# A change to a kernel

A Trainium2 kernel in Tile. Each change is traced through the code before it is run; then its result is given, and at the end why.

## The inputs

From the reference program:

~~~python
D_MODEL = 1024
BATCH = 1
SEQ = 512
DEPTH = 2
GRID_W = 64
CTX_LEN = 256
N_MIXERS = 3
EPS = 1e-6
N_HEADS = 16
N_KV_HEADS = 4
HEAD_DIM = D_MODEL // N_HEADS
Q_PER_KV = N_HEADS // N_KV_HEADS
QKV_DIM = (N_HEADS + 2 * N_KV_HEADS) * HEAD_DIM
ROPE_THETA = 10000.0
Q_BLOCK = 128
POOL_WINDOWS = (2, 4, 8, 16)
POOL_GROUP = D_MODEL // len(POOL_WINDOWS)
SSM_D_INNER = 2 * D_MODEL
SSM_HEAD_DIM = 64
SSM_HEADS = SSM_D_INNER // SSM_HEAD_DIM
SSM_GROUPS = 4
SSM_HPG = SSM_HEADS // SSM_GROUPS
SSM_STATE = 128
SSM_CONV = 4
SSM_CHUNK = 128
SSM_GN = SSM_GROUPS * SSM_STATE
SSM_CONV_DIM = SSM_D_INNER + 2 * SSM_GN
SSM_IN_DIM = SSM_D_INNER + SSM_CONV_DIM + 2 * SSM_HEADS
DT_MIN = 0.001
DT_MAX = 0.1
MOE_GROUPS = 4
MOE_EXPERTS_PER_GROUP = 8
MOE_EXPERTS = MOE_GROUPS * MOE_EXPERTS_PER_GROUP
MOE_TOPK = 2
MOE_HIDDEN = 512
MOE_BLOCK = 256
N_ATTN_LAYERS = (DEPTH + 2) // N_MIXERS
N_POOL_LAYERS = (DEPTH + 1) // N_MIXERS
N_SSM_LAYERS = DEPTH // N_MIXERS
~~~

The reference program's inputs, by name, type and shape:

~~~text
x: float32 [1, 512, 1024]
c: float32 [1, 1024]
ctx: float32 [1, 256, 1024]
c_ctx: float32 [1024]
w_ada: float32 [2, 1024, 6144]
b_ada: float32 [2, 6144]
norm_mix_g: float32 [2, 1024]
norm_ffn_g: float32 [2, 1024]
final_norm_g: float32 [1024]
attn_w_qkv: float32 [1, 1024, 1536]
attn_w_o: float32 [1, 1024, 1024]
attn_q_norm_g: float32 [1, 64]
attn_k_norm_g: float32 [1, 64]
pool_w: float32 [1, 4, 256, 256]
pool_scale: float32 [1, 1024]
ssm_w_in: float32 [0, 1024, 5184]
ssm_conv_w: float32 [0, 4, 3072]
ssm_conv_b: float32 [0, 3072]
ssm_dt_bias: float32 [0, 2, 32]
ssm_a_log: float32 [0, 2, 32]
ssm_d: float32 [0, 2, 32]
ssm_norm_g: float32 [0, 2048]
ssm_w_out: float32 [0, 2048, 1024]
moe_w_router_group: float32 [2, 1024, 4]
moe_w_router_expert: float32 [2, 1024, 32]
moe_w_gate_up: float32 [2, 32, 1024, 1024]
moe_w_down: float32 [2, 32, 512, 1024]
~~~

## The kernel

This version passes the check below. Parts that the changes do not touch are left out, as marked.

~~~python
from collections import deque
from contextlib import ExitStack
import numpy as np
import concourse.bass as bass
import concourse.tile as tile
from concourse import bacc, mybir
from concourse.bass import ds
from concourse.bass_utils import run_bass_kernel_spmd
F32 = mybir.dt.float32
F32R = mybir.dt.float32r
BF16 = mybir.dt.bfloat16
I32 = mybir.dt.int32
# ... lines 13 to 16 left out
D = 1024
KD = D // 128
SEQ = 512
NT = SEQ // 128
CTX = 256
NC_ = CTX // 128
NKEY = SEQ + CTX
# ... lines 24 to 80 left out
class Stream:
# ... lines 82 to 86 left out
    def add(self, src, shape, key=None):
# ... lines 88 to 98 left out
    def get(self, *key):
        while True:
            for n, (k, t) in enumerate(self.ready):
                if not key or k == key:
                    del self.ready[n]
                    return t
            self.fill(max(self.limit, self.out + 1))
    def done(self, n=1):
        self.out -= n
        self.fill()
# ... lines 109 to 119 left out
    def tile(self, shape, dt, tag=None, name=None, bufs=None):
        tag = self.names.get(tag, tag)
        return self.pool.tile(shape, dt, tag=tag, name=name, bufs=self.bufs[tag])
# ... lines 123 to 126 left out
    def tile(self, shape, dt, tag=None, name=None, bufs=None):
        self.n[tag] += 1
        return self.tiles[tag][self.n[tag] % len(self.tiles[tag])]
class Kernel:
# ... lines 131 to 167 left out
        self.xt = [self.big([128, 2, D], F32, "x") for _ in range(2)]
        for j in range(NT):
            self.nc.sync.dma_start(self.x(j), self.a["x"][j * 128:(j + 1) * 128])
    def x(self, j):
        return self.xt[j // 2][:, j % 2]
    def load_consts(self):
# ... lines 174 to 193 left out
        self.cols = cp.tile([128, 144], F32, name="cols")
# ... lines 195 to 205 left out
    def plan_stream(self):
        a = self.a
        st = self.st = Stream(self.nc, self.s8)
# ... lines 209 to 266 left out
    def ada_begin(self, ps, i, b, tag="ada"):
# ... lines 268 to 270 left out
    def ada_part(self):
# ... lines 272 to 280 left out
        if self.ada_k == 4 * KD:
            self.ada_rows = self.sm.tile([128, 512], F32, name="ada_rows", bufs=1)
            nc.vector.tensor_copy(self.ada_rows, self.ada_ps)
    def ada_sums(self, i, b, other=()):
        nc = self.nc
        acc = self.big([128, 2048], F32, "acc")
        self.acc.append(acc)
        for k in range(KD):
            w = self.st.get("ada", i, b, k)
            for j in range(4):
                q = slice(j * 512, (j + 1) * 512)
                if k in other:
                    nc.scalar.activation(w[:, q] if k else acc[:, q], w[:, q], AF.Copy, scale=self.cond[:, k, 0:1])
# ... lines 294 to 299 left out
                if j == 3:
                    self.st.done()
                yield
    def ada_sums2(self, i, b):
        nc = self.nc
        acc = self.big([128, 2048], F32, "acc")
        self.acc.append(acc)
        for k in range(KD):
            w = self.st.get("ada", i, b, k)
            u, v = slice(0, ADA_CUT), slice(ADA_CUT, 2048)
            if k:
                nc.vector.scalar_tensor_tensor(acc[:, u], w[:, u], self.cond[:, k, 0:1], acc[:, u], op0=ALU.mult, op1=ALU.add)
                nc.scalar.activation(w[:, v], w[:, v], AF.Copy, scale=self.cond[:, k, 0:1])
                nc.gpsimd.tensor_tensor(acc[:, v], acc[:, v], w[:, v], op=ALU.add)
            else:
                nc.vector.tensor_scalar(acc[:, u], w[:, u], self.cond[:, k, 0:1], None, op0=ALU.mult)
                nc.scalar.activation(acc[:, v], w[:, v], AF.Copy, scale=self.cond[:, k, 0:1])
            self.st.done()
            yield
    def ada_total(self, i, b, no_dve=False):
# ... lines 320 to 325 left out
        rows = self.sm.tile([128, 512], F32, name="ada_rows", bufs=1)
        (nc.scalar.copy if no_dve else nc.vector.tensor_copy)(rows, p)
        return lambda: self.ada_place(i, b, rows, no_dve=no_dve)
    def ada_some(self, n):
        for _ in range(n):
            k = next(self.ada, None)
            if k is None:
                return
            if k == 0:
                self.ada_begin(self.ps, 0, 1)
# ... lines 336 to 343 left out
    def ada_place(self, i, b, rows, tag="tr", no_dve=False):
        nc = self.nc
        eng = nc.gpsimd if no_dve else nc.vector
        if b:
            q = slice(64 * (b - 1), 64 * b)
            eng.tensor_tensor(self.gates[q], self.gates[q], rows[q], op=ALU.add)
# ... lines 350 to 353 left out
        gains = {1: self.cols[:, 16 + 8 * i:24 + 8 * i], 4: self.cols[:, 32 + 8 * i:40 + 8 * i]}
        tv = lambda z: z.rearrange("p (j n) -> p n j", j=2)
        for m in (2 * b, 2 * b + 1):
            if m in (2, 5):
                continue
            for cond in range(2 if (i == 0 and m < 2) else 1):
                t = self.cp.tile([128, KD], F32, name=f"mod{i}{m}{cond}")
                j0 = 2 * (m % 2)
                bias = self.cols[:, 48 + 48 * i + 8 * m:56 + 48 * i + 8 * m]
# ... lines 363 to 366 left out
                eng.tensor_tensor(tv(t), src, tv(bias), op=ALU.add)
# ... lines 368 to 370 left out
    def row_bcast(self, bank, m, g, eng=None):
        nc = self.nc
        for h in range(2):
# ... lines 374 to 376 left out
            (nc.scalar.copy if eng is nc.scalar else nc.vector.tensor_copy)(g[:, h * 512:(h + 1) * 512], p)
    def rstd_steps(self, r, ss, first, name):
        nc, sm, n = self.nc, self.sm, r.shape[1]
        v, t = (sm.tile([128, n], F32, name=name + z) for z in "vt")
        nc.vector.scalar_tensor_tensor(v, ss, 1.0 / D, first, op0=ALU.mult, op1=ALU.add)
        nc.scalar.activation(r, v, AF.Sqrt)
        yield
        nc.vector.reciprocal(r, r)
        nc.vector.tensor_mul(t, r, r)
        nc.vector.tensor_mul(t, t, v)
        nc.vector.tensor_scalar(t, t, -0.5, 1.5, op0=ALU.mult, op1=ALU.add)
        nc.vector.tensor_mul(r, r, t)
        yield
    def rstd_of(self, ss, n, d, name, fill=None):
        nc, sm = self.nc, self.sm
        v = sm.tile([128, n], F32, name=name + "v")
        nc.vector.tensor_scalar(v, ss, 1.0 / d, EPS, op0=ALU.mult, op1=ALU.add)
        r = sm.tile([128, n], F32, name=name + "r")
# ... lines 395 to 398 left out
        t = sm.tile([128, n], F32, name=name + "t")
# ... lines 400 to 404 left out
    def sumsq(self, xs, outs):
        nc = self.nc
        ss = self.sm.tile([128, len(xs)], F32, name="ss")
        for j, x in enumerate(xs):
            junk = outs[j]
            if j % 2 == 0:
                nc.scalar.activation(junk, x, AF.Square, accum_out=ss[:, j:j + 1])
            else:
                nc.vector.scalar_tensor_tensor(junk, x, 1.0, x, op0=ALU.mult, op1=ALU.mult, accum_out=ss[:, j:j + 1])
        return ss
    def big(self, shape, dt, name):
        return self.s8.tile(shape, dt, tag="s8", name=name)
    def split(self, w, hi, lo, eng=None):
        self.nc.scalar.activation(hi, w, AF.Copy)
        (eng or self.nc.vector).tensor_tensor(lo, w, hi.bitcast(F32), op=ALU.subtract)
    def weight_parts(self, *key, engs=(None,)):
        whl, steps = {}, []
        def step(h, k):
            if k == 0:
                w = self.st.get(*key, h)
                for part in range(2):
                    whl[part, h] = self.big([128, 4, 512], F32R, "whl")
                whl[h] = w
            self.split(whl[h][:, k], whl[0, h][:, k], whl[1, h][:, k], engs[k % len(engs)])
            if k == 3:
                self.st.done()
        return whl, deque(lambda h=h, k=k: step(h, k) for h in range(2) for k in range(4))
    def matmul3(self, p, lhs, whl, ks=range(KD), half=None):
        for k in ks:
            if half and k == KD // 2:
                half()
            for n, (pa, pb) in enumerate(((0, 0), (0, 1), (1, 0))):
                self.nc.tensor.matmul(p, lhs(pa, k), whl[pb, k // 4][:, k % 4], start=(k + n == 0), stop=(k == KD - 1 and n == 2))
    def attention_layer(self, sa):
# ... lines 439 to 443 left out
        self.ps = Banks(pool(sa, "psA", 1, space=PSUM), {"o": 1, "ada": 1}, {"lg": "ada"})
# ... lines 445 to 448 left out
        with ExitStack() as s2:
            self.pp = pool(s2, "P", 2)
            self.attend()
    def project(self, s1):
        nc, a, st, pool, sm, ps, ps3 = self.nc, self.a, self.st, self.pool, self.sm, self.ps, self.ps3
        ap = self.ap
        tp = pool(s1, "tmpA", 1)
        rest = self.big([128, 6 * NT * HD + 256], F32, "rest")
# ... lines 457 to 465 left out
        self.ada_begin(ps, 0, 0)
        st.fill(KD + 2)
        self.load_x()
        st.limit = 3
# ... lines 470 to 476 left out
        xn = [self.big([128, 2, D], F32, "xn") for _ in range(3)]
        xnj = lambda j: xn[j // 2][:, j % 2]
        def square(js, n, eng, ss):
            x, o = self.xc[:, js[n] - NT] if js[n] >= NT else self.x(js[n]), xnj(js[n])
            if eng is nc.scalar:
                nc.scalar.activation(o, x, AF.Square, accum_out=ss[:, n:n + 1])
            else:
                nc.vector.scalar_tensor_tensor(o, x, 1.0, x, op0=ALU.mult, op1=ALU.mult, accum_out=ss[:, n:n + 1])
        def scale(js, n, eng, r):
            x, o = self.xc[:, js[n] - NT] if js[n] >= NT else self.x(js[n]), xnj(js[n])
            if eng is nc.scalar:
                nc.scalar.activation(o, x, AF.Copy, scale=r[:, n:n + 1])
            else:
                eng.tensor_scalar(o, x, r[:, n:n + 1], 0.0, op0=ALU.mult, op1=ALU.add)
        js = (4, 5)
        ss = sm.tile([128, 2], F32, name="ss2")
        square(js, 0, nc.scalar, ss)
        square(js, 1, nc.vector, ss)
        r = self.rstd_of(ss, 2, D, "n2")
        scale(js, 0, nc.vector, r)
        scale(js, 1, nc.scalar, r)
        hT, ph = {}, {}
        def h_turn(cond, k):
# ... lines 500 to 502 left out
            else:
                if k % 2 == 0:
                    ph["c"] = ps3.tile([128, 512], F32, tag="mm", name="ph") if k < 6 else ps.tile([128, 512], F32, tag="o", name="ph")
# ... lines 506 to 509 left out
        def h_make(cond, k):
            tg = f"q{k % 3 + 1}"
            h32 = tp.tile([128, 512], F32, tag=tg, bufs=2, name="h32")
            if cond == 0:
                if k % 4 == 0:
                    for part in range(2):
                        hT[part, k // 4] = self.big([128, 4, SEQ], F32R, "hT")
# ... lines 517 to 520 left out
            for z in range(1 + cond):
                A, B = (self.AB[0, m, cond][:, k + z:k + z + 1] for m in (1, 0))
                nc.scalar.activation(h32[:, z * w:(z + 1) * w], ph.pop((cond, k + z)), AF.Identity, bias=B, scale=A)
            nc.vector.tensor_copy(hi, h32)
            (nc.vector if k % 4 < 2 else nc.gpsimd).tensor_tensor(lo, h32, hi.bitcast(F32), op=ALU.subtract)
        for k in range(KD):
            h_turn(1, k)
        for _ in range(4 * KD):
# ... lines 529 to 531 left out
        ss = sm.tile([128, NT], F32, name="ss4")
        for _ in range(4):
            work.popleft()()
        self.ada_end()
        for part in range(2):
            hT[part, 2] = self.big([128, KD, CTX], F32R, "hTc")
        for z in range(4):
            h_make(1, 2 * z)
            for _ in range((0, 1, 1, 2)[z]):
                work.popleft()()
            if z >= 2:
                square(js, 2 * z - 4, nc.scalar, ss)
                square(js, 2 * z - 3, nc.vector, ss)
        r = self.rstd_of(ss, NT, D, "n4")
        for j, eng in enumerate((nc.scalar, nc.gpsimd, nc.vector, nc.gpsimd)):
            scale(js, j, eng, r)
        heads = lambda z: z.rearrange("p (h d) -> p h d", d=HD)
        def product(ch, j, whl, half=None):
            p = self.ps3.tile([128, 512], F32, tag="mm", name="pmm")
            if j < NT:
                self.matmul3(p, lambda z, k: hT[z, k // 4][:, k % 4, j * 128:(j + 1) * 128], whl, half=half)
            else:
                self.matmul3(p, lambda z, k: hT[z, 2][:, k, (j - NT) * 128:(j - NT + 1) * 128], whl, half=half)
            return p
        def turned(ch, j, p, meanwhile):
            nh, tab = (8, tabs["q"]) if ch < 2 else (NKV, tabs["k"])
            w = nh * HD
            sq = tp.tile([128, 512], F32, tag="q2", name="sq", bufs=2)
            nc.scalar.activation(sq[:, :w], p[:, :w], AF.Square)
            placed()
            if self.v is None:
                self.v = self.big([128, NT + NC_, NKV * HD], F32, "v")
            if ch == 2:
                nc.scalar.activation(self.v[:, j], p[:, 256:512], AF.Copy)
            ss = sm.tile([128, nh], F32, name=f"ssh{nh}")
            nc.vector.tensor_reduce(ss, heads(sq[:, :w]), axis=AX, op=ALU.add)
            r = self.rstd_of(ss, nh, HD, f"h{nh}", meanwhile)
# ... lines 569 to 580 left out
        def parted(ch, j, q3, q2, eng=nc.vector):
            if q2 is not None:
                q = q3 if eng is nc.vector else rest[:, 128:128 + 8 * HD].rearrange("p (h d) -> p h d", d=HD)
                eng.tensor_tensor(q, q3, q2, op=ALU.add)
                q3 = q
            hl = ap.tile([128, 8, 2, HD], F32R, name="hl")
            if eng is nc.gpsimd:
                eng.tensor_copy(hl[:, :, 0], q3)
                eng.tensor_tensor(hl[:, :, 1], q3, hl[:, :, 0].bitcast(F32), op=ALU.subtract)
            elif ch < 2:
                self.split(q3, hl[:, :, 0], hl[:, :, 1])
            else:
                self.split(q3[:, :, None, :].to_broadcast([128, NKV, 2, HD]), hl[:, :NKV], hl[:, NKV:])
            return ch, j, hl
        def place(ch, j, hl):
            tok = slice(j * 128, (j + 1) * 128)
            if self.kT is None:
                self.kT = [self.big([128, 2, NKEY], F32R, "kT") for _ in range(4)]
            if ch < 2 and j == 0:
                self.qT[ch] = [self.big([128, 4, SEQ], F32R, "qT") for _ in range(2)]
            for h4 in range(2):
# ... lines 602 to 604 left out
                if ch < 2:
                    later.append((self.qT[ch][h4][:, :, tok], pt.rearrange("p (h t) -> p h t", h=4)))
                else:
                    for kp in range(2):
                        later.append((self.kT[2 * kp + h4][:, :, tok],
                                      pt[:, kp * 256:(kp + 1) * 256].rearrange("p (h t) -> p h t", h=2)))
        later = []
        def placed():
            while later:
                nc.scalar.activation(*later.pop(0), AF.Copy)
        def make_tabs():
            nc.gpsimd.tensor_copy(self.tri_b, rest[:, :128])
            p = ps3.tile([128, 512], F32, tag="tr", name="pc")
            nc.tensor.transpose(p[:, :48], rows1, self.ident[:48, :48])
            nc.vector.tensor_copy(self.cols[:, 96:], p[:, :48])
# ... lines 620 to 628 left out
        def others(n, work):
            def meanwhile():
                if n - 2 in P2:
                    P3[n - 2] = parted(*P2.pop(n - 2))
# ... lines 633 to 648 left out
        for n, (ch, j) in enumerate(seq):
# ... lines 650 to 653 left out
            half = {1: lambda: chunks((3, 4, 5), range(3))}.get(n)
            P1[n] = ch, j, product(ch, j, whl, half)
# ... lines 656 to 665 left out
        hl = parted(*P2.pop(N - 1), nc.gpsimd)
        self.last = lambda: (place(*hl), placed())
        nc.scalar.activation(sm.tile([128, 1], F32, name="warm", bufs=1), self.ones[:, 0:1], AF.Exp)
        self.ada_some(ADA_FIRST)
    def attend(self):
        nc, st, sm, ps, ps3 = self.nc, self.st, self.sm, self.ps, self.ps3
        NK = NT + NC_
        steps = [(kp, qt, gp, kvl) for kp in range(2) for qt in range(NT) for gp in range(2) for kvl in range(2)]
        P, pT, o, S, mx, total, R, over = {}, {}, {}, {}, {}, {}, {}, []
        def scores(n):
            kp, qt, gp, kvl = steps[n]
            P[n] = self.pp.tile([128, 2, NKEY], F32, name="P")
            for g in range(2):
                s = S[n, g] = ps3.tile([128, 1024], F32, tag="S", name="S")
                for n0, n1 in ((0, 512), (512, NKEY)):
                    for part in range(2):
                        nc.tensor.matmul(s[:, n0:n1], self.qT[kp][kvl][:, 2 * gp + g, qt * 128:(qt + 1) * 128],
                                         self.kT[2 * kp + part][:, kvl, n0:n1], start=(part == 0), stop=(part == 1))
                m = mx[n, g] = sm.tile([128, 1], F32, name="mx", bufs=4)
                nc.vector.tensor_reduce(m, s[:, :NKEY], axis=AX, op=ALU.max, negate=True)
        def expo(n):
            _, _, gp, kvl = steps[n]
            if n % 4 == 0:
                total[n // 4] = sm.tile([128, 4, 2], F32, name="total")
            for g in range(2):
                nc.scalar.activation(P[n][:, g], S.pop((n, g))[:, :NKEY], AF.Exp, bias=mx[n, g],
                                     accum_out=total[n // 4][:, 2 * gp + g, kvl:kvl + 1])
        def turn(n, c2):
            if c2 == 0:
                pT[n] = self.big([128, NK, 256], F32, "pT")
            pt = ps3.tile([128, 2, 256], F32, tag="PT", name="PT")
            for cc in range(2):
                for g in range(2):
                    c = 2 * c2 + cc
                    nc.tensor.transpose(pt[:, cc, g * 128:(g + 1) * 128], P[n][:, g, c * 128:(c + 1) * 128], self.ident)
            return pT[n][:, 2 * c2:2 * c2 + 2], pt
        def values(n, cs):
            kp, qt, gp, _ = steps[n]
            if gp == 0 and cs[0] == 0:
                o[n // 4] = ps.tile([128, 512], F32, tag=("o", "ada")[n // 4 % 2], name="o")
# ... lines 706 to 710 left out
            if gp == 1 and cs[-1] == NK - 1:
                over.append(n // 4)
# ... lines 713 to 718 left out
        def inverse(q):
            s = total.pop(q)
            nc.vector.reciprocal(s, s)
            t = self.ap.tile([128, 2, 512], F32, tag="hl", name="on") if q < 7 else self.pp.tile([128, 2, NKEY], F32, name="P")[:, :, :512]
            nc.gpsimd.tensor_copy(t[:, 0].rearrange("p (g e d) -> p g e d", g=4, e=2), s[:, :, :, None].to_broadcast([128, 4, 2, HD]))
            R[q] = t
        def turn_inverse(q):
            t = R[q]
            r = ps.tile([128, 512], F32, tag=("ada", "o")[q % 2], name="r")
# ... lines 728 to 730 left out
        self.ssh = [sm.tile([128, NT], F32, name=f"ssx{h}", bufs=1) for h in range(2)]
        def half_square(j):
            o = self.ap.tile([128, 2, 512], F32, tag="hl", name="ot")
            nc.scalar.activation(o[:, 0], self.x(j)[:, :512], AF.Square, accum_out=self.ssh[0][:, j:j + 1])
        N = len(steps)
        sums = self.ada_sums2(0, 2), self.ada_sums2(1, 0), self.ada_sums(1, 1, (1,))
        out = {}
        for n in range(N + 3):
            if n < N:
                if n % 8 == 0:
                    self.ohl[n // 16, n // 8 % 2] = self.big([128, 2, 4, SEQ // 2], F32R, "ohl")
# ... lines 742 to 744 left out
            if 0 < n <= N:
                d = [turn(n - 1, c2) for c2 in range(2)]
                nc.scalar.activation(*d[0], AF.Copy)
                nc.vector.tensor_copy(*d[1])
            if n < N:
                expo(n)
                for _ in range(int(n not in ADA_REST) if n < 24 else 1 + n % 2):
                    next(sums[n // 12])
# ... lines 753 to 769 left out
            if N - 9 < n < N:
                st.limit = 2
# ... lines 772 to 789 left out
            if n >= N:
                self.out_add(0, n - N, out.pop(n - N))
                half_square(n - N)
                for _ in range(4):
                    if work:
                        work.popleft()()
                for _ in range(ADA_LAST[n - N]):
                    next(sums[2])
        nc.scalar.activation(sm.tile([128, 1], F32, name="warm", bufs=1), self.ones[:, 0:1], AF.Sqrt)
        st.fill(8)
        self.out_add(0, 3, out.pop(3))
        half_square(3)
        self.w2, self.sums = w2, sums[2]
    def norm_attended(self):
        nc, st, sm, mp, pm, w2 = self.nc, self.st, self.sm, self.mp, self.pm, self.w2
# ... lines 805 to 808 left out
        def turn(j, h):
# ... lines 810 to 813 left out
            t[j, h] = mp.tile([128, 512], F32, tag="scat" if n % 3 else "aT", name="xT", bufs=2 if n % 3 else 1)
            n += 1
            nc.scalar.copy(t[j, h], p)
        def add(j, p):
            sl = slice(512, 1024)
            u = mp.tile([128, 512], F32, name="act")
            nc.vector.tensor_mul(u, p, self.gw[:, 0, sl])
            nc.vector.tensor_tensor(self.x(j)[:, sl], self.x(j)[:, sl], u, op=ALU.add)
            u = mp.tile([128, 512], F32, name="act")
            nc.scalar.activation(u, self.x(j)[:, sl], AF.Square, accum_out=self.ssh[1][:, j:j + 1])
        def norm(j, fill=None):
            ss = sm.tile([128, 1], F32, name="ss1")
            nc.vector.tensor_add(ss, self.ssh[0][:, j:j + 1], self.ssh[1][:, j:j + 1])
            r.append(self.rstd_of(ss, 1, D, f"n1{j}", fill))
        OH = mp.tile([128, NT, 256], F32R, name="OH")
        banks, hl = {}, {}
        low = lambda j, k: self.norm_low(j, r[j], *hl[j], k)
        def zeros(k, tag):
            banks[k] = pm.tile([128, 512], F32, tag=tag, name="pga")
            nc.tensor.matmul(banks[k], self.tri_b[:, 0:1].to_broadcast([128, 128]), self.ones_b[:, 0:1].to_broadcast([128, 512]),
                             start=True, stop=False)
        def gather(k, js, parts=range(2)):
            for z in range(2):
                for j in js:
                    for part in parts:
                        nc.tensor.matmul(banks[k][:, z * 256:(z + 1) * 256],
                                         self.parts[part][j // 2][:, j % 2, (k + z) * 128:(k + z + 1) * 128], OH[:, j], start=False,
                                         stop=(z == 1 and j == NT - 1 and part == 1))
        def product(j, ks, p):
            self.matmul3(p, lambda z, k: self.ohl[k // 4, j // 2][:, z, k % 4, j % 2 * 128:(j % 2 + 1) * 128], w2, ks)
        for j in range(NT):
            p = pm.tile([128, 512], F32, tag="gu"[j % 2], name="po")
# ... lines 846 to 855 left out
            if j > 1:
                self.choose(slice(0, 2) if j == 2 else slice(2, 3))
            product(j, range(cut, KD), p)
            add(j, p)
            if j == 1:
                st.fill(10)
            if j < NT - 1:
                norm(j, (lambda: low(j - 1, 0)) if j else None)
                if j:
                    low(j - 1, 1)
            for _ in range(ADA_LAST[3 + j]):
                next(self.sums)
        st.fill(12)
# ... lines 869 to 877 left out
        norm(3, lambda: low(2, 0))
# ... lines 879 to 881 left out
        low(2, 1)
        self.one_hot_tile(OH, 0, 2)
        self.add_shift(3, r[3])
        self.choose(slice(3, 4))
# ... lines 886 to 891 left out
        low(3, 0)
# ... lines 893 to 896 left out
        low(3, 1)
        self.spread_two()
        xe = self.big([128, KD, 256], F32, "xe")
# ... lines 900 to 913 left out
    def prepare_out(self):
        self.gw = self.big([128, 2, D], F32, "gw")
        self.row_spread(0, self.gw[:, 0])
        self.nc.sync.dma_start(self.gw[:, 1, :NWR], self.a["w_router"][0])
    def row_spread(self, n, to):
        self.nc.sync.dma_start(to, bass.AP(tensor=self.row.tensor, offset=self.row.offset + n * D, ap=[[0, 128], [1, D]]))
# ... lines 920 to 925 left out
    def out_add(self, n, j, p):
        nc = self.nc
        sl = slice(n * 512, (n + 1) * 512)
# ... lines 929 to 931 left out
    def router(self, i, dst):
# ... lines 933 to 946 left out
        self.bw = self.sm.tile([128, NG + NE], F32, name="bw", bufs=1)
# ... lines 948 to 950 left out
    def norm_begin(self):
        self.parts = [[], []]
        self.L = self.sm.tile([128, NT, NG + NE], F32, name="L", bufs=1)
        self.lg = self.bank("lg")
    def norm_high(self, j, r):
        if j % 2 == 0:
            for z in range(2):
                self.parts[z].append(self.big([128, 2, D], F32R, "xnp"))
        hi, lo = (self.parts[z][j // 2][:, j % 2] for z in range(2))
        self.nc.scalar.activation(in_two(hi), by_two(self.x(j)), AF.Copy, scale=r)
        return hi, lo
    def norm_low(self, j, r, hi, lo, k):
        self.nc.vector.scalar_tensor_tensor(in_two(lo)[:, :, k], by_two(self.x(j))[:, :, k], r, in_two(hi.bitcast(F32))[:, :, k],
                                            op0=ALU.mult, op1=ALU.subtract)
    def split_norm(self, j, r, y=None):
        nc = self.nc
        hi, lo = self.norm_high(j, r)
        if y is None:
            for k in range(2):
                self.norm_low(j, r, hi, lo, k)
        else:
            nc.scalar.activation(in_two(y), by_two(self.x(j)), AF.Copy, scale=r)
            nc.gpsimd.tensor_tensor(lo, y, hi.bitcast(F32), op=ALU.subtract)
# ... lines 974 to 981 left out
    def route_begin(self):
        mp = self.mp
        t = lambda shape, name, dt=F32: mp.tile([128] + shape, dt, name="r_" + name)
# ... lines 985 to 993 left out
        self.pr = self.pm.tile([128, 512], F32, tag="t", name="pr")
# ... lines 995 to 1029 left out
    def rank(self, js):
# ... lines 1031 to 1035 left out
        q = slice(js.start, js.stop)
# ... lines 1037 to 1044 left out
    def spread_two(self):
        for c in range(2):
            self.spread(self.oh[c], self.oh8[c], slice(0, NT))
    def route(self):
        self.route_begin()
        self.choose(slice(0, NT))
# ... lines 1051 to 1053 left out
    def shares(self):
        nc, mp, v = self.nc, self.mp, self.nc.vector
        t = lambda shape, name, dt=F32: mp.tile([128] + shape, dt, name="r_" + name)
        G, top = self.L[:, :, 0:NG], self.top
        pg = t([NT, NG], "pg")
        v.tensor_tensor(pg, G, self.m4[:, :, None].to_broadcast([128, NT, NG]), op=ALU.subtract)
# ... lines 1060 to 1074 left out
        v.tensor_tensor(whl[:, 1], w, whl[:, 0].bitcast(F32), op=ALU.subtract)
        return whl
    def slots(self):
        nc, mp, pm, v = self.nc, self.mp, self.pm, self.nc.vector
        t = lambda shape, name, dt=F32: mp.tile([128] + shape, dt, name="r_" + name)
# ... lines 1080 to 1082 left out
        pw = pm.tile([128, 512], F32, tag="c", name="pw")
        tmp = t([NT, NE], "tmp")
        for c in range(2):
# ... lines 1086 to 1088 left out
            ro = mp.tile([128, NT, 128], F32R, tag="scat", name="ro", bufs=2)
# ... lines 1090 to 1101 left out
        for e in range(2):
            q = slice(64 * e, 64 * e + 64)
            v.tensor_copy(self.sinv[q], sl[q, 0, e::2])
            v.tensor_tensor(self.sw[q], sl[q, 1, e::2], sl[q, 2, e::2], op=ALU.add)
    def gather(self, i, k, OH, n, xe):
        nc, pm = self.nc, self.pm
        p = pm.tile([128, 512], F32, tag="t" if k % 2 else "ga", name="pga")
        z = 0
        for j in range(NT):
            for part in range(2):
                nc.tensor.matmul(p[:, :n], self.parts[part][j // 2][:, j % 2, k * 128:(k + 1) * 128], OH[:, j], start=(z == 0),
# ... lines 1113 to 1115 left out
    def modulated(self, i, k, p, xe):
# ... lines 1117 to 1120 left out
        else:
            nc.scalar.activation(xe, p, AF.Identity, bias=B[:, k:k + 1], scale=A[:, k:k + 1])
    def up(self, xe, off, weights, after=lambda k: None):
        nc, mp, pm = self.nc, self.mp, self.pm
        pg = pm.tile([128, 512], F32, tag="g", name="pgate")
        pu = pm.tile([128, 512], F32, tag="u", name="pup")
# ... lines 1127 to 1133 left out
        act = mp.tile([128, 512], F32, name="act")
# ... lines 1135 to 1137 left out
    def turn_act(self, act):
        nc, mp, pm = self.nc, self.mp, self.pm
        pt = pm.tile([128, 512], F32, tag="g", name="paT")
        for j in range(4):
            nc.tensor.transpose(pt[:, j * 128:(j + 1) * 128], act[:, j * 128:(j + 1) * 128], self.ident)
        aT = mp.tile([128, 4, 128], F32, name="aT")
        nc.scalar.activation(aT.rearrange("p a b -> p (a b)"), pt, AF.Copy)
        return aT
    def down(self, aT, weights, w, gf, after=lambda k: None):
        nc, mp, pm = self.nc, self.mp, self.pm
        py = [pm.tile([128, 512], F32, tag="y", name="py") for _ in range(2)]
        for j in range(4):
            wd = weights(j)
            for h in range(2):
                for e in range(2):
                    nc.tensor.matmul(py[h][64 * e:64 * e + 64], aT[:, j, 64 * e:64 * e + 64], wd[e][:, h * 512:(h + 1) * 512],
                                     start=(j == 0), stop=(j == 3), tile_position=(0, 64 * e))
            after(j)
        y = self.big([128, 2, D], F32R, "y")
        y = [y[:, :, h * 512:(h + 1) * 512] for h in range(2)]
        for h in range(2):
            self.gated(py[h], w, gf, h, y[h])
        for h in range(2):
            nc.vector.tensor_tensor(y[h][:, 1], py[h], y[h][:, 0].bitcast(F32), op=ALU.subtract)
        return y
    def gated(self, py, w, gf, h, y):
        nc = self.nc
        nc.vector.scalar_tensor_tensor(py, py, w, gf[:, h * 512:(h + 1) * 512], op0=ALU.mult, op1=ALU.mult)
        nc.scalar.activation(y[:, 0], py, AF.Copy)
    def scatter(self, inv):
        P = self.mp.tile([128, SEQ], F32R, name="scat", bufs=2)
        self.nc.vector.tensor_scalar(P, self.iota, inv, None, op0=ALU.is_equal)
        return P
    def combine(self, P, y, h, tags=("c",)):
        nc, pm = self.nc, self.pm
        def unit(j):
            p = pm.tile([128, 512], F32, tag=tags[j % len(tags)], name="pc")
            for part in range(2):
                nc.tensor.matmul(p, P[:, j * 128:(j + 1) * 128], y[:, part], start=(part == 0), stop=(part == 1))
            xs = self.x(j)[:, h * 512:(h + 1) * 512]
            nc.vector.tensor_add(xs, xs, p)
# ... lines 1179 to 1230 stand in the diff
    def overflow(self, i, gf):
        nc, tc, mp, a = self.nc, self.tc, self.mp, self.a
        rko = mp.tile([128, NT, NE], F32, name="r_tmp")
        banks, self.pm = self.pm, Fixed(self.pm)
        pm = self.pm
        wts = self.big([128, 2, D], F32, "wo")
        nc.vector.tensor_copy(rko, self.rk)
        n = nc.values_load(self.fullest[0:1, 0:1], min_val=0, max_val=SEQ, skip_runtime_bounds_check_because="a count of tokens")
        with tc.For_i(CAP, n, CAP):
            nc.vector.tensor_scalar(rko, rko, -float(CAP), None, op0=ALU.add)
            whl = self.shares()
            with tc.For_i(0, NPAIR, 1) as p:
                rp = mp.tile([128, NT, 2], F32, name="rp")
                nc.vector.tensor_copy(rp, rko[:, :, ds(2 * p, 2)])
                wp = mp.tile([128, NT, 8], F32R, name="wp")
                tw = mp.tile([128, 2, NT, 2], F32, name="tw")
                for z in range(2):
                    for c in range(2):
                        nc.vector.tensor_tensor(tw[:, c], self.oh[c][:, :, ds(2 * p, 2)],
                                                whl[:, z, c].bitcast(F32)[:, :, None].to_broadcast([128, NT, 2]), op=ALU.mult)
                    nc.vector.tensor_tensor(wp[:, :, 2 * z:2 * z + 2], tw[:, 0], tw[:, 1], op=ALU.add)
                nc.vector.tensor_copy(wp[:, :, 4:8], self.tcol[:, :, None].to_broadcast([128, NT, 4]))
                OH = mp.tile([128, NT, 128], F32R, tag="scat", name="OHo", bufs=2)
                for j in range(NT):
                    nc.vector.tensor_tensor(OH[:, j].rearrange("p (e s) -> p e s", e=2),
                                            self.iota[:, None, 0:CAP].to_broadcast([128, 2, CAP]),
                                            rp[:, j, :, None].to_broadcast([128, 2, CAP]), op=ALU.is_equal)
                pw = pm.tile([128, 512], F32, tag="t", name="pwo")
                for j in range(NT):
                    nc.tensor.matmul(pw[:, 0:8], OH[:, j], wp[:, j], start=(j == 0), stop=(j == NT - 1))
                s = mp.tile([128, 8], F32, name="so")
                nc.vector.tensor_copy(s, pw[:, 0:8])
                w = mp.tile([128, 1], F32, name="wo")
                for e in range(2):
                    q = slice(64 * e, 64 * e + 64)
# ... lines 1266 to 1269 left out
                def load(name, k):
                    q = slice(k // 2 * 256, (k // 2 + 1) * 256)
# ... lines 1272 to 1274 left out
                y = self.down(self.turn_act(act), lambda k: load("moe_w_down", k), w, gf)
                P = self.scatter(s[:, 4:5])
                for h in range(2):
                    for unit in self.combine(P, y[h], h):
                        unit()
        self.pm = banks
# ... lines 1281 to 1284 left out
    def one_hot(self, g):
        OH = self.mp.tile([128, NT, 256], F32R, name="OH")
# ... lines 1287 to 1289 left out
    def moe(self, i, late, then=lambda: None, first=None, later=iter(())):
        nc, st = self.nc, self.st
        gf = self.fw[:, 0]
        xe, OH = ({0: first}, {}) if first is not None else ({}, {0: self.one_hot(0)})
        def gather(g, k):
            if k == 0:
                xe[g] = self.big([128, KD, 256], F32, "xe")
            self.gather(i, k, OH[g], 256, xe[g][:, k])
        self.overflow(i, gf)
        early = self.slots()
        st.fill(RING + 2)
        hold, comb = {}, []
        def up_weights(p, k):
            if p in ENDS:
                t = st.get()
                return t[:, 0], t[:, 1]
            if k % 2 == 0:
                hold[0] = [st.get(), st.get()]
            return hold[0][0][:, k % 2], hold[0][1][:, k % 2]
        def down_weights(k):
            if k % 2 == 0:
                hold[0] = [st.get(), st.get()]
            return hold[0][0][:, k % 2], hold[0][1][:, k % 2]
        def used(p, k):
            if p == 0:
                next(early, None)
                if k in (4, 6):
                    next(later, None)
            if p in ENDS:
                st.done()
            elif k % 2:
                st.done(2)
        for k in range(KD if first is None else 0):
            gather(0, k)
        st.limit -= 2
        for p in range(NPAIR):
# ... lines 1326 to 1329 left out
            for _ in early:
# ... lines 1331 to 1340 left out
            aT = self.turn_act(act)
            for unit in turns or comb[6:]:
                unit()
            if p in (NPAIR - 3, NPAIR - 2):
                next(late, None)
            w, inv = self.sw[:, p:p + 1], self.sinv[:, p:p + 1]
            if p == NPAIR - 1:
                nc.scalar.activation(self.sm.tile([128, 1], F32, name="warm", bufs=1), self.rk[:, 0, 0:1], AF.Sqrt)
                return self.last_down(aT, w, gf, inv, then)
            y = self.down(aT, down_weights, w, gf, lambda k: k % 2 and st.done(2))
            P = self.scatter(inv)
            comb = [unit for h in range(2) for unit in self.combine(P, y[h], h)]
    def prepare_pool(self):
        nc, a = self.nc, self.a
        gw = self.gw = self.big([128, 2, D], F32, "gw")
        pw = self.pw = self.big([128, 8, 256], F32, "pw")
# ... lines 1357 to 1367 left out
    def scaled(self, norms, outs):
        nc = self.nc
        engs = nc.vector, None, nc.vector, nc.gpsimd
        for j, r in norms:
            if engs[j] is None:
                nc.scalar.activation(outs[j], self.x(j), AF.Copy, scale=r)
            else:
                engs[j].tensor_scalar(outs[j], self.x(j), r, 0.0, op0=ALU.mult, op1=ALU.add)
    def pool_layer(self, norms):
        nc, mp, pm, st, sm, pw = self.nc, self.mp, self.pm, self.st, self.sm, self.pw
        xn = [self.big([128, 2, D], F32, "xn") for _ in range(2)]
        xnj = [xn[j // 2][:, j % 2] for j in range(NT)]
        self.ada_begin(pm, 1, 2, "ga")
        def ada(n):
            for _ in range(4 * n):
# ... lines 1383 to 1387 left out
        def turned(k):
            ab = self.big([128, 3, SEQ + 2 * PAD], F32, "pab")
# ... lines 1390 to 1392 left out
            p = pm.tile([128, 512], F32, tag=("y", "c")[k // 2 % 2], name="pt")
            for j in range(NT):
                nc.tensor.transpose(p[:, j * 128:(j + 1) * 128], xnj[j][:, k * 128:(k + 1) * 128], self.ident)
            nc.scalar.activation(h[:, PAD:PAD + SEQ], p, AF.Identity, bias=B[:, k:k + 1], scale=A[:, k:k + 1])
            return ab
        cur, diff = {}, {}
        def sums(k, ab, eng):
            g = k // 2
            h, c, other = (ab[:, z] for z in range(3))
            eng.tensor_tensor(c[:, 1:], h[:, 1:], h[:, :-1], op=ALU.add)
            w, lo, hi = 2, 1, SEQ + 2 * PAD
            while w < WINDOWS[g]:
                o = w // 2
                eng.tensor_tensor(other[:, lo + o:hi - o], c[:, lo:hi - 2 * o], c[:, lo + 2 * o:hi], op=ALU.add)
                c, other, w, lo, hi = other, c, 2 * w, lo + o, hi - o
            for e, t0 in ((0, PAD), (8, PAD + SEQ - 8)):
                eng.tensor_tensor(c[:, t0:t0 + 8], c[:, t0:t0 + 8], self.edge[:, 16 * g + e:16 * g + e + 8], op=ALU.mult)
            cur[k] = c, other
        def less(k, ab):
            q = slice(PAD, PAD + SEQ)
            c, diff[k] = cur.pop(k)
            nc.vector.scalar_tensor_tensor(diff[k][:, q], c[:, q], 1.0 / WINDOWS[k // 2], ab[:, 0, q], op0=ALU.mult,
                                           op1=ALU.subtract)
        def project(g):
            ps = []
            for jj in range(2):
                p = pm.tile([128, 2, 256], F32, tag=(("g", "u"), ("y", "t"))[g % 2][jj], name="pp")
                for j in range(2):
                    for z in range(2):
                        nc.tensor.matmul(p[:, j], diff[2 * g + z][:, PAD + (2 * jj + j) * 128:PAD + (2 * jj + j + 1) * 128],
                                         pw[:, 2 * g + z], start=(z == 0), stop=(z == 1))
                ps.append(p)
            return g, ps
        ss = sm.tile([128, NT, 4], F32, name="ss16")
        def added(g, ps):
            q = slice(g * 256, (g + 1) * 256)
            for jj in range(2):
                xs = self.xt[jj][:, :, q]
                nc.vector.tensor_add(xs, xs, ps[jj])
                for j in (2 * jj, 2 * jj + 1):
                    junk = mp.tile([128, 256], F32, name="act")
                    nc.scalar.activation(junk, self.x(j)[:, q], AF.Square, accum_out=ss[:, j, g:g + 1])
        xT = []
        def turn(k, tag, eng):
            if not xT:
                xT.extend(self.big([128, 4, 512], F32, "xT") for _ in range(2))
            p = pm.tile([128, 512], F32, tag=tag, name="pb")
            for j in range(NT):
                nc.tensor.transpose(p[:, j * 128:(j + 1) * 128], self.x(j)[:, k * 128:(k + 1) * 128], self.ident)
            (nc.scalar.copy if eng is nc.scalar else nc.vector.tensor_copy)(xT[k // 4][:, k % 4], p)
# ... lines 1443 to 1451 left out
        sums(7, ab[7], nc.gpsimd)
        sums(5, ab[5], nc.gpsimd)
        for k in (0, 1):
            sums(k, ab[k], nc.vector)
# ... lines 1456 to 1460 left out
        sums(3, ab[3], nc.gpsimd)
        sums(6, ab[6], nc.vector)
        less(6, ab.pop(6))
        less(7, ab.pop(7))
        added(*p0)
# ... lines 1466 to 1468 left out
        sums(4, ab[4], nc.vector)
        less(4, ab.pop(4))
        less(5, ab.pop(5))
        added(*p3)
        p2 = project(2)
        sums(2, ab[2], nc.vector)
# ... lines 1475 to 1478 left out
        added(*p2)
# ... lines 1480 to 1482 left out
        added(*p1)
# ... lines 1484 to 1488 left out
        turn(4, "y", nc.vector)
        turn(5, "c", nc.scalar)
        logits(0, 1, 6, 7)
        st4 = sm.tile([128, NT], F32, name="ss4")
        nc.vector.tensor_reduce(st4, ss, axis=AX, op=ALU.add)
        r = self.rstd_of(st4, NT, D, "n4")
        y = []
        def parted(j):
            if j % 2 == 0:
                y.append(self.big([128, 2, D], F32, "y"))
            self.split_norm(j, r[:, j:j + 1], y[j // 2][:, j % 2])
        parted(0)
        turn(2, "y", nc.vector)
        turn(3, "c", nc.scalar)
        logits(4, 5, 2, 3)
        for j in range(NT):
            self.add_shift(j, r[:, j:j + 1])
        st.fill(RING + 1)
        for j in range(1, NT):
            parted(j)
        self.fw = self.gw
        self.row_bcast(self.bank, 5, self.fw[:, 0], nc.scalar)
    def row_load(self, name, rows):
        for h in range(2):
            self.nc.sync.dma_start(rows(h), self.a[name].rearrange("(h n) -> h n", h=2)[h:h + 1])
    def prepare_final(self):
        self.gn = self.big([128, D], F32, "gn")
        self.row_load("final_norm_g", lambda h: self.gates[32 * h:32 * h + 1])
        yield
        self.row_bcast(self.bank, 2, self.gn)
    def gained(self):
        self.xg = [self.big([128, 512], F32, "xg") for _ in range(NT)]
        for j in range(NT):
            self.nc.gpsimd.tensor_tensor(self.xg[j], self.x(j)[:, :512], self.gn[:, :512], op=ALU.mult)
# ... lines 1523 to 1533 stand in the diff
         "norm_mix_g": f("norm_mix_g"), "norm_ffn_g": f("norm_ffn_g"), "final_norm_g": f("final_norm_g"),
         "attn_w_qkv": f("attn_w_qkv")[0], "attn_q_norm_g": f("attn_q_norm_g")[0], "attn_k_norm_g": f("attn_k_norm_g")[0],
         "pool_w": f("pool_w")[0], "pool_scale": f("pool_scale")[0],
         "moe_w_gate_up": f("moe_w_gate_up"), "moe_w_down": f("moe_w_down")}
    wo = f("attn_w_o")[0].reshape(2, 2, QPK, HD, D).transpose(1, 3, 0, 2, 4)
    a["attn_w_o"] = np.ascontiguousarray(wo.reshape(128, KD, D))
    wr = np.zeros((2, 128, NWR), np.float32)
    wk = wr[:, :, :KD * (NG + NE)].reshape(2, 128, KD, NG + NE)
    wk[..., :NG] = f("moe_w_router_group").reshape(2, KD, 128, NG).transpose(0, 2, 1, 3)
    wk[..., NG:] = f("moe_w_router_expert").reshape(2, KD, 128, NE).transpose(0, 2, 1, 3)
    wr[:, :, :KD * (NG + NE)] = wk.reshape(2, 128, -1)
    a["w_router"] = wr
    a["consts"] = make_consts()
    return a
def program(a, stop=None):
    nc = bacc.Bacc("TRN2", target_bir_lowering=False, num_devices=1)
    aps = {n: nc.dram_tensor(f"in_{n}_dram", v.shape, mybir.dt.from_np(v.dtype), kind="ExternalInput").ap() for n, v in a.items()}
    out = nc.dram_tensor("out_0_dram", (SEQ, D), F32, kind="ExternalOutput").ap()
    with tile.TileContext(nc) as tc:
        Kernel(tc, aps, out, stop).build()
    return nc
def kernel(**inputs):
    a = lay_out(inputs)
    nc = program(a)
    r = run_bass_kernel_spmd(nc, [{f"in_{n}_dram": v for n, v in a.items()}], core_ids=[0])
    return r.results[0]["out_0_dram"].reshape(1, SEQ, D)
~~~

## The check

Each version is built for the chip and then run in the instruction-level simulator with its race detector on. The run must end, and the outputs must be finite and agree with the reference within bounds. A version can fail by a data race, a semaphore race, a deadlock, NaN or inf, wrong values, a read of memory that it has not written, or a refusal by the build. The simulator fills memory that was never written with NaN and refuses most reads of bytes that still belong to an earlier tile. Tile gives a tile its slot at its first write; tiles of one tag take their slots in the order in which the code first writes them, while other ready work may be reordered; a deadlock over slots is found when the kernel is built. The race detector takes semaphore waits and drains, with what follows from them, as order. Queue order serves between TensorE's matmuls and transposes, except in the row-tile case below; on another engine it does not order a compute instruction's write after an earlier compute instruction's read, whatever the distance. It also counts as data races, when nothing orders them, two engines on one PSUM bank and 32-partition quadrant, reads included; two matmuls from different row tiles of one tiling mode into one bank and quadrant; and two Pool instructions in which different Q7 cores both read or both write the same 16 partitions, the cores being counted from each operand's start partition. A wait on an engine's compute instruction covers its earlier compute instructions. Most reads of SBUF or PSUM bytes last written under another tensor's name are refused, padding included.

## Change 1, to the kernel above

~~~diff
--- before.py
+++ after.py
@@ -1179,52 +1179,94 @@
         return [lambda j=j: unit(j) for j in range(NT)]
     def last_down(self, aT, w, gf, inv, after):
         nc, mp, pm, st = self.nc, self.mp, self.pm, self.st
-        ss = [self.sm.tile([128, NT], F32, name=f"sq{h}") for h in range(2)]
+        cols = (0, 512), (512, 768), (768, 1024)
+        ss = [self.sm.tile([128, NT], F32, name=f"sq{z}") for z in range(3)]
         P = self.scatter(inv)
-        py = [pm.tile([128, 512], F32, tag="y", name="py") for _ in range(2)]
-        y = [self.big([128, 2, 512], F32R, "y") for _ in range(2)]
-        def products(h, q):
-            wd = st.get()
+        py = [pm.tile([128, 512], F32, tag=t, name="py") for t in "yyt"]
+        y = [self.big([128, 2, b - a], F32R, "y") for a, b in cols]
+        wds = []
+        def products(z, q):
+            a, b = cols[z]
+            if z < 2:
+                wds.append(st.get())
+            wd = wds[q + 2 * (z > 0)][:, :, :, a % 512:a % 512 + b - a]
             for j in range(2):
                 for e in range(2):
-                    nc.tensor.matmul(py[h][64 * e:64 * e + 64], aT[:, 2 * q + j, 64 * e:64 * e + 64], wd[:, e, j],
+                    nc.tensor.matmul(py[z][64 * e:64 * e + 64, :b - a], aT[:, 2 * q + j, 64 * e:64 * e + 64], wd[:, e, j],
                                      start=(q + j == 0), stop=(q + j == 2), tile_position=(0, 64 * e))
-            st.done()
-        def parted(h):
-            self.gated(py[h], w, gf, h, y[h])
-            nc.vector.tensor_tensor(y[h][:, 1], py[h], y[h][:, 0].bitcast(F32), op=ALU.subtract)
-        def added(h, then=None):
-            ps = [pm.tile([128, 512], F32, tag=t, name="pc") for t in ("c", "g", "c", "u")]
+            if z != 1:
+                st.done()
+        def high(z):
+            a, b = cols[z]
+            p = py[z][:, :b - a]
+            nc.vector.scalar_tensor_tensor(p, p, w, gf[:, a:b], op0=ALU.mult, op1=ALU.mult)
+            nc.scalar.activation(y[z][:, 0], p, AF.Copy)
+        def low(z):
+            a, b = cols[z]
+            nc.vector.tensor_tensor(y[z][:, 1], py[z][:, :b - a], y[z][:, 0].bitcast(F32), op=ALU.subtract)
+        def sums(z, p, j):
             for part in range(2):
-                for j in range(NT):
-                    nc.tensor.matmul(ps[j], P[:, j * 128:(j + 1) * 128], y[h][:, part], start=(part == 0), stop=(part == 1))
-            for j in range(NT):
-                xs = self.x(j)[:, h * 512:(h + 1) * 512]
-                nc.vector.tensor_add(xs, xs, ps[j])
-                nc.scalar.activation(mp.tile([128, 512], F32, name="act"), xs, AF.Square, accum_out=ss[h][:, j:j + 1])
-                if then:
-                    then(j)
-        products(0, 0)
-        products(0, 1)
-        parted(0)
-        products(1, 0)
-        added(0)
+                nc.tensor.matmul(p, P[:, j * 128:(j + 1) * 128], y[z][:, part], start=(part == 0), stop=(part == 1))
+        def square(z, j, eng=None):
+            a, b = cols[z]
+            xs, o = self.x(j)[:, a:b], mp.tile([128, 512], F32, name="act")[:, :b - a]
+            if eng is nc.vector:
+                nc.vector.scalar_tensor_tensor(o, xs, 1.0, xs, op0=ALU.mult, op1=ALU.mult, accum_out=ss[z][:, j:j + 1])
+            else:
+                nc.scalar.activation(o, xs, AF.Square, accum_out=ss[z][:, j:j + 1])
+        def half(p, j):
+            xs = self.x(j)[:, :512]
+            nc.vector.tensor_add(xs, xs, p)
+            square(0, j)
+        def quarter(z, p, jj):
+            xs = self.xt[jj][:, :, slice(*cols[z])]
+            nc.vector.tensor_add(xs, xs, p)
+        for q in range(2):
+            products(0, q)
+        high(0)
+        low(0)
+        for q in range(2):
+            products(1, q)
+        high(1)
+        ps = [pm.tile([128, 512], F32, tag=t, name="pc") for t in ("c", "g", "c", "u")]
+        for j in range(NT):
+            sums(0, ps[j], j)
+        for q in range(2):
+            products(2, q)
+        half(ps[0], 0)
+        low(1)
+        for j in range(1, NT):
+            half(ps[j], j)
         after()
-        products(1, 1)
-        parted(1)
+        high(2)
+        pq = {}
+        def quarter_sums(z, tags):
+            for jj in range(2):
+                p = pq[z, jj] = pm.tile([128, 2, 256], F32, tag=tags[jj], name="pc")
+                for j in range(2):
+                    sums(z, p[:, j], 2 * jj + j)
+        quarter_sums(1, ("ga", "y"))
+        quarter(1, pq[1, 0], 0)
+        low(2)
+        quarter(1, pq[1, 1], 1)
+        quarter_sums(2, ("c", "g"))
+        for j in range(NT):
+            square(1, j)
         nc.vector.tensor_scalar(ss[0], ss[0], 1.0 / D, EPS, op0=ALU.mult, op1=ALU.add)
         r = [self.sm.tile([128, 2], F32, name=f"nr{z}") for z in range(2)]
-        steps = [self.rstd_steps(r[z], ss[1][:, 2 * z:2 * z + 2], ss[0][:, 2 * z:2 * z + 2], f"n{z}") for z in range(2)]
-        def then(j):
-            if j == 2:
-                next(steps[0])
-        added(1, then)
+        steps = []
+        for jj in range(2):
+            quarter(2, pq[2, jj], jj)
+            if jj == 0:
+                nc.vector.scalar_tensor_tensor(ss[0], ss[1], 1.0 / D, ss[0], op0=ALU.mult, op1=ALU.add)
+            square(2, 2 * jj)
+            square(2, 2 * jj + 1, nc.vector)
+            q = slice(2 * jj, 2 * jj + 2)
+            steps.append(self.rstd_steps(r[jj], ss[2][:, q], ss[0][:, q], f"n{jj}"))
+            next(steps[jj])
         def norms():
-            next(steps[0])
-            next(steps[1])
             for z in range(2):
-                if z:
-                    next(steps[1])
+                next(steps[z])
                 for j in range(2):
                     yield 2 * z + j, r[z][:, j:j + 1]
         return norms()
@@ -1523,11 +1565,10 @@
     def final(self, norms):
         nc = self.nc
         for j, r in norms:
-            o = [self.big([128, 512], F32, "o") for _ in range(2)]
-            nc.scalar.activation(o[0], self.xg[j], AF.Copy, scale=r)
-            nc.vector.scalar_tensor_tensor(o[1], self.x(j)[:, 512:], r, self.gn[:, 512:], op0=ALU.mult, op1=ALU.mult)
-            for h in range(2):
-                nc.sync.dma_start(self.out[j * 128:(j + 1) * 128, h * 512:(h + 1) * 512], o[h])
+            o = self.big([128, D], F32, "o")
+            nc.scalar.activation(o[:, :512], self.xg[j], AF.Copy, scale=r)
+            nc.vector.scalar_tensor_tensor(o[:, 512:], self.x(j)[:, 512:], r, self.gn[:, 512:], op0=ALU.mult, op1=ALU.mult)
+            nc.sync.dma_start(self.out[j * 128:(j + 1) * 128], o)
 def lay_out(inputs):
     f = lambda n: np.ascontiguousarray(np.asarray(inputs[n]))
     a = {"x": f("x")[0], "c": f("c")[0], "ctx": f("ctx")[0], "c_ctx": f("c_ctx"), "w_ada": f("w_ada"), "b_ada": f("b_ada"),
~~~

### Trace

1. Hunks in order.
 - `last_down` setup: `cols` becomes three ranges (512, 256, 256 wide). `ss` becomes three [128, 4] tiles `sq0..sq2`. `py` takes three PSUM tiles with tags y, y, t. `y` takes three s8 tiles. `wds` keeps stream tiles.
 - `products(z, q)`: slices the weight tile by columns and moves `st.get` and `st.done`.
 - `high`, `low`, `sums`, `square`, `half`, `quarter`: `gated`, `parted` and `added` split up. `quarter` adds into `self.xt[jj]`, shape [128, 2, 256].
 - Main sequence: tags c, g, c, u for the halves; ga, y for quarter 1; c, g for quarter 2; `after()` between.
 - Norm tail: `ss[0]`, `ss[1]`, `ss[2]` are folded, with `rstd_steps` per pair; `norms()` is shortened.
 - `final`: one [128, 1024] s8 tile and one DMA per token tile.

2. Stream count. Trips: z=0 q=0 gets `wds[0]`, index 0+0, done. q=1 gets `wds[1]`, index 1, done. z=1 q=0 gets `wds[2]`, index 0+2, no done; q=1 gets `wds[3]`, index 3, no done. z=2 gets nothing and uses indices 2 and 3 with one done each. That is four gets and four dones, as before, in the order (half 0: q 0, 1; half 1: q 0, 1). Columns: z=1 gives `512 % 512 = 0`, so 0:256 of half 1; z=2 gives 768 % 512 = 256, so 256:512. The old `wd[:, e, j]` fed a 512-wide output, so the tile's fourth dimension holds 512 and the slice is in bounds. The count balances.

3. Product legality. Output `py[z][64*e:64*e+64, :b-a]` with `tile_position=(0, 64*e)`: column tiles 0 and 64, one row tile, contraction over 128 partitions. `start` is q+j==0, `stop` is q+j==2, with trips (0,0), (0,1), (1,0), (1,1): q+j is 0, 1, 1, 2, so there is one start and one stop per e. Could the start of e=1 clear the bits of e=0? The Trainium skill's PSUM page says that first_mm clears the bank only on the quadrants written; e=0 writes quadrants 0-1 and e=1 writes 2-3. The three z values are in three banks. Closed.

4. `high(z)`: `scalar_tensor_tensor(p, p, w, gf[:, a:b])` has one PSUM tensor and one SBUF tensor of equal width, fp32 into PSUM. ACT writes `y[z][:, 0]`, [128, 256] for z>0. `low(z)` reads `py[z][:, :b-a]` and the same `y[z][:, 0]` that `high` wrote. Each `low(z)` stands after its `high(z)` and before its second matmul part: low(0) precedes `sums(0, ...)`, low(1) precedes `quarter_sums(1, ...)`, low(2) precedes `quarter_sums(2, ...)`. Only the written part of each y and py tile is read. No NaN source.

5. Two groups in one bank: `p[:, j]` for j=0, 1 share a 2 KiB bank (2*256*4 bytes). Does the j=1 start destroy j=0? Written order is j=0 part 0 (start), j=0 part 1 (stop), j=1 part 0 (start), j=1 part 1. The start clears bits, not data, and j=0 is complete by then. If the scheduler put j=1 part 0 ahead of j=0 part 1, the sum would be lost. low(1) and low(2) stand before all four matmuls in code, but their part 1 operand can become ready later. Two TensorE accesses to one bank of one tile keep queue order in the dependency tracking, so the written order holds. Closed by `for j in range(2): sums(z, p[:, j], 2 * jj + j)` with part innermost.

6. PSUM slots. The printed tags g, u, t, ga, y and c, with `py` needing two y tiles at once and `ps` two c tiles, fill eight banks if the rest have one each. By hand: py[0], py[1] take both y slots, py[2] takes t. `turn_act` had g and `up` had g and u; both are read out before `aT` and `act` exist. `ps` takes c, g, c, u.
 - Quarter 1: ga, then a third y. Does the third y wait for something that comes later? py[0] ends with `low(0)`, already issued, so its slot frees.
 - Quarter 2: c waits for `half(ps[0], 0)`, g waits for `half(ps[1], 1)`; both precede it.
 - t for py[2]: the printed users of t in this phase (`gather`, `pwo`) are consumed before. `self.pr` belongs to routing.
 - ga: `gather` is the printed user here; the pool layer's `ada_begin(pm, 1, 2, "ga")` comes after `last_down` returns. What `late` and `then` take is left out. Any temporary bank that is read out at once would only delay, unless its slot is held by a tile that is still used later in the code.
 No wait cycle is found in the printed lines.

7. s8 slots. Order of first writes, the stream's own tiles apart: y[0], y[1], whatever `after()` takes, y[2]. Does y[2] wait on something that waits on y[2]? All four `st.done` precede `after()`, and before the change all four preceded the y[1] of `parted(1)`, so the stream holds no more at that point. y[0] frees after `sums(0, ...)`. y[1] frees after `quarter_sums(1, ...)`, which needs `low(1)`, P and banks ga and y, none of which needs y[2]. So even with every slot full, y[1] itself frees one, but whatever `after()` takes is first written before y[2] and may take it. Likely closed, but the s8 count, on which y[2]'s slot rests, is left out.

8. Residual adds. `half` covers columns 0:512 for four tiles. `quarter(1, ...)` covers 512:768 for token tiles 2jj and 2jj+1, since `xt[jj][:, i]` is `x(2*jj + i)`; `quarter(2, ...)` covers 768:1024. `sums(z, p[:, j], 2*jj+j)` uses P columns of the same token tile. Shapes are [128, 2, 256] on both sides, one PSUM input. Every column is added once.

9. `after()` still comes after all four halves, so `gained`, which reads `x(j)[:, :512]`, sees final values. `gf[:, a:b]` read by high(2) after `after()`: the old `parted(1)` read `gf` there too, on the same tile, and Tile tracks any writer.

10. Squares. `square(0, j)` in `half`; `square(1, j)` for j 0..3 after both `quarter(1, ...)`; `square(2, ...)` after the matching `quarter(2, ...)`. `mp.tile([128, 512], name="act")[:, :b-a]` is written only and not read. The DVE form has two equal SBUF inputs starting at partition 0, so its inputs do not start in different quadrants. `accum_out` columns of `ss[2]` are 0, 2 from ACT and 1, 3 from DVE, each written before `ss[2][:, q]` is read.

11. Arithmetic. `ss[0]` becomes s0/D + EPS, then at jj=0 s1/D is added once for all four columns (all of `ss[1]` is issued by then). `rstd_steps` adds s2/D. Total is mean plus EPS. Is the fold repeated at jj=1? `if jj == 0` closes it. In-place output with an identical pattern is elementwise.

12. Generators: `next(steps[jj])` runs v and Sqrt to the first yield; `norms` runs `next(steps[z])` to the second yield, where r is final, before yielding `r[z][:, j:j+1]` for j 0, 1. There is no third next, so no StopIteration. The names `n0v`, `n1v` and so on are unchanged. The new `sq2` is 16 bytes per partition before padding.

13. `final`: ACT writes `o[:, :512]`, DVE writes `o[:, 512:]`, the DMA reads all 1024 columns to 128 contiguous output rows. Four 4 KiB tiles replace eight, so s8 pressure falls. Its source `self.xg[j]` is written in `gained`.

14. Weighing. No fault follows from a printed line. The riskiest new access is the pair of accumulation groups sharing one bank in `quarter_sums`, closed by part innermost and the bank's TensorE order. Next are the slots y[2] and ga: y[1]'s release does not depend on y[2], the printed ga users end beforehand, and the s8 count is left out; hidden users in `late` and `then` keep some doubt. The forecast is a pass.

Verdict before the run: it passes the check (chance of passing: 86 in 100).

### Result

The version passed the check. It also gave the right result on a Trainium2 chip.

## Why change 1 passed

A near version read memory that it had not written, or went out of bounds:

~~~text
RuntimeError: Attempt to read data for sbuf tensor y_6652 (id: 805) accessed memory that's potentially conflicting with
  - wt_6522 (line 94, 
~~~

From that version to this one:

~~~diff
--- before.py
+++ after.py
@@ -1241,12 +1241,14 @@
         high(2)
         pq = {}
-        for z, tags in ((1, ("ga", "y")), (2, ("c", "g"))):
+        def quarter_sums(z, tags):
             for jj in range(2):
                 p = pq[z, jj] = pm.tile([128, 2, 256], F32, tag=tags[jj], name="pc")
                 for j in range(2):
                     sums(z, p[:, j], 2 * jj + j)
+        quarter_sums(1, ("ga", "y"))
         quarter(1, pq[1, 0], 0)
         low(2)
         quarter(1, pq[1, 1], 1)
+        quarter_sums(2, ("c", "g"))
         for j in range(NT):
             square(1, j)
~~~

The easiest place to break is the order in which the second matmul operand is produced. `sums` reads `y[z][:, part]` for both parts: part 0 is written by `high(z)` and part 1 only by `low(z)`. In this version `low(1)` stands before `quarter_sums(1, ("ga", "y"))`, and `low(2)` stands before `quarter_sums(2, ("c", "g"))`, so every read has its writer earlier in the code.

The near version ran one loop over z = 1 and z = 2 ahead of `low(2)`. Its z = 2 matmuls with part 1 read `y[2][:, 1]` when only `high(2)` had written that tile. Those bytes still belonged to the slot's earlier tenant. The message names a `y` tile conflicting with `wt_6522`; it names no instruction, but of the reads that the diff moves, only the part 1 matmuls of z = 2 stood before their writer. Splitting the loop into a function and calling it for z = 2 after `low(2)` puts exactly that read after its writer.

The deciding rule is the check's own, confirmed by the message: most reads of bytes last written under another tensor's name are refused, this matmul operand's included. A write that comes later in the code cannot serve as the source of an earlier read. The run on the chip also gave the right result.

The trace in hindsight. The forecast was right, and step 4 decided it: it listed each `low(z)` against its second matmul part and placed low(2) before `quarter_sums(2, ...)`. That is the order that the near version lacks. Step 6 left hidden users of the PSUM tags in `late` and `then` open, and step 7 left the s8 slot count open; the pass settles both for the build, which found no slot deadlock. Step 9 took `after()` to lead to `gained`, which rested on a left-out call.

To carry over. When a split operand's high and low parts are written by separate calls and matmuls are moved between them, check for each tile that every part's write precedes its first read in the code, above all where a loop gathers several tiles' reads.
